# A change to a kernel

A Trainium2 kernel in raw Bass. Each change is traced through the code before it is run; then its result is given, and at the end why.

## The inputs

From the reference program:

~~~python
D_MODEL = 1024
BATCH = 1
SEQ = 256
DEPTH = 2
DEC_BATCH = 8
DEC_SEQ = 1
PAST_LEN = 256
PAGE_SIZE = 128
N_HEADS = 16
HEAD_DIM = D_MODEL // N_HEADS
MOBA_BLOCK = 256
MOBA_TOPK = 3
QUERY_CHUNK = 64
CONV_WIDTH = 31
D_FF = 2816
N_EXPERTS = 8
MOE_TOPK = 2
D_FF_EXPERT = 3584
EXPERT_GROUP = 128
N_ATTN_LAYERS = (DEPTH + 1) // 2
N_CONV_LAYERS = DEPTH // 2
LN_EPS = 1e-5
DEEPNORM_ALPHA = (2 * DEPTH) ** 0.25
DEEPNORM_BETA = (8 * DEPTH) ** -0.25
kernel_name = 'moba_conformer_moe_decoder_step'
~~~

The reference program's inputs, by name, type and shape:

~~~text
x_prompt: float32 [1, 256, 1024]
x_sample: float32 [8, 1, 1024]
cache_k: float32 [1, 20, 128, 16, 64]
cache_v: float32 [1, 20, 128, 16, 64]
state_conv: float32 [1, 8, 30, 1024]
page_table: int32 [8, 2]
c_prompt: float32 [1, 1024]
c_sample: float32 [8, 1024]
ada_w: float32 [2, 1024, 6144]
ada_b: float32 [2, 6144]
ln_g: float32 [2, 2, 1024]
ln_b: float32 [2, 2, 1024]
attn_w_qkv: float32 [1, 1024, 3072]
attn_w_o: float32 [1, 1024, 1024]
conv_w_pw1: float32 [1, 1024, 2048]
conv_b_pw1: float32 [1, 2048]
conv_w_dw: float32 [1, 31, 1024]
conv_b_dw: float32 [1, 1024]
conv_ln_g: float32 [1, 1024]
conv_ln_b: float32 [1, 1024]
conv_w_pw2: float32 [1, 1024, 1024]
conv_b_pw2: float32 [1, 1024]
ffn_w1: float32 [1, 1024, 2816]
ffn_w3: float32 [1, 1024, 2816]
ffn_w2: float32 [1, 2816, 1024]
moe_w_router: float32 [1, 1024, 8]
moe_b_router: float32 [1, 8]
moe_w1: float32 [1, 8, 1024, 3584]
moe_w3: float32 [1, 8, 1024, 3584]
moe_w2: float32 [1, 8, 3584, 1024]
~~~

## The kernel

This version passes the check below. Parts that the changes do not touch are left out, as marked.

~~~python
from contextlib import ExitStack
import concourse.bass as bass
from concourse import mybir
F32 = mybir.dt.float32
F32R = mybir.dt.float32r
I32 = mybir.dt.int32
U32 = mybir.dt.uint32
ALU = mybir.AluOpType
ACT = mybir.ActivationFunctionType
AX = mybir.AxisListType
P = 128
D = 1024
KC = D // P
TP = 256
NS = 8
T = TP + NS
TILES = ((0, 128), (128, 128), (256, NS))
H, HD = 16, 64
PAST = 256
PAGES = PAST // P
# ... lines 21 to 35 left out
RING = 7
SLOTW = 2048
# ... lines 38 to 65 left out
def build(nc, x_prompt, x_sample, cache_k, cache_v, state_conv, page_table, c_prompt, c_sample,
# ... lines 67 to 71 left out
    with ctx:
# ... lines 73 to 75 left out
        def ev(name):
            if name not in sems:
                sems[name] = ctx.enter_context(nc.semaphore(name))
            return sems[name]
        ring = sb("ring", [P, RING, SLOTW])
        xT = sb("xT", [P, KC, T])
        hT = sb("hT", [P, KC, T])
        h_hi = sb("h_hi", [P, KC, T], F32R)
        h_lo = sb("h_lo", [P, KC, T], F32R)
# ... lines 85 to 90 left out
        prm = sb("prm", [P, 512])
        adaT = sb("adaT", [P, 2, 48, 9])
        ident = sb("ident", [P, P])
        ones = sb("ones", [P, P])
        mean_w = sb("mean_w", [P, P])
        before = sb("before", [P, P])
# ... lines 97 to 104 left out
        t8 = sb("t8", [P, KC, NS])
# ... lines 106 to 109 left out
        pages_sb = sb("pages_sb", [1, NS * PAGES], I32)
        arow_sb = sb("arow_sb", [P, 2, 512])
        cT_sb = sb("cT_sb", [P, KC * 32])
        cT = cT_sb[:, :].rearrange("p (c n) -> p c n", n=32)
# ... lines 114 to 118 left out
        def carve(start):
            at = [start]
            def take(n, parts=P):
                a = at[0]
                at[0] += n
                assert at[0] <= arena_end, at[0]
                return arena[0:parts, a:a + n]
# ... lines 126 to 128 left out
        A = carve(0)
# ... lines 130 to 133 left out
        kx_tok = kx.rearrange("p (i n) -> p i n", i=2)
        kx_s = A(D)
# ... lines 136 to 142 left out
        e16 = A(16)
        e8 = A(NS)
        e8T = rstd[0:NS, 0:P]
        slope8 = A(H)
        slope8_c = A(1)
        st_p = A(16)
        ss = A(H, NS)
        t16 = A(H)
# ... lines 151 to 154 left out
        rows = arena[:, r_off:r_off + 512].rearrange("p (i n) -> p i n", i=4)
# ... lines 156 to 231 left out
        y_rows = [ring[:, i, 0:D] for i in range(3)]
        moe.close()
        stream = []
        w_qkv, w_o = attn_w_qkv[0], attn_w_o[0]
        def block(name, w, c0, k0=0, kn=KC, split=True):
            src = w[k0 * P:(k0 + kn) * P, c0:c0 + 256].rearrange("(k p) n -> p k n", p=P)
# ... lines 238 to 256 stand in the diff
        PAGES_AT = ((0, 1), (2, 3), (4,), (5,), (6,), (7,), (), ())
        for c in range(KC):
            if c + 2 < KC:
                qkv_block(KV[c + 2])
            else:
# ... lines 262 to 290 left out
        index = {s[0]: n for n, s in enumerate(stream)}
# ... lines 292 to 294 left out
        split_no = {name: q for q, name in enumerate(splits)}
        used = {}
        freed = {}
        for n, (_n, loads, _who) in enumerate(stream):
            per_pos[n % RING] += 16 * len(loads)
            loaded.append(per_pos[n % RING])
        slot_sem = [ev(f"slot{i}_loaded") for i in range(RING)]
# ... lines 302 to 305 left out
        def slot_of(name, w=256):
            return ring[:, index[name] % RING, :].rearrange("p (k n) -> p k n", n=w)
        def wait_slot(eng, name):
            n = index[name]
            eng.wait_ge(slot_sem[n % RING], loaded[n])
        psum_filled, psum_drained = ev("psum_filled"), ev("psum_drained")
        order = []
# ... lines 313 to 341 left out
        class Steps:
            def __init__(self, eng, sem):
                self.eng, self.sem, self.n, self.open = eng, sem, {}, {}
            def __call__(self, ins, sem=None, by=1):
                sem = self.sem if sem is None else sem
# ... lines 347 to 350 left out
            def add(self, sem, by):
                self.settle()
                self.eng.sem_inc(sem, by)
                self.n[id(sem)] = self.n.get(id(sem), 0) + by
            def reach(self, behind):
                self.eng.wait_ge(self.sem, self.n[id(self.sem)] - behind)
            def settle(self):
                for key, sem in self.open.items():
                    self.eng.wait_ge(sem, self.n[key])
                self.open = {}
            def announce(self, name):
                self.settle()
                self.eng.sem_inc(ev(name), 1)
        @block_.tensor
        def _(pe):
            def group(name):
                n = len(order)
                if n >= NBANK:
                    pe.wait_ge(psum_drained, n - NBANK + 1)
                order.append(name)
                where[name] = n
                return banks[:, n % NBANK, :]
            def filled(ins):
                ins.then_inc(psum_filled, 1)
            def slot_done(name):
                used[index[name]] = (psum_filled, len(order))
            def halves(name, k, m):
                i = (split_no[name] * UNITS + k // 4) % SPLITS
                cols = slice((k % 4) * 256 + m * P, (k % 4) * 256 + (m + 1) * P)
                return w_hi[:, i, cols], w_lo[:, i, cols]
            def wait_split(name):
                pe.wait_ge(ev("w_lo_ready"), UNITS * (split_no[name] + 1))
            def dense(slots, x_hi, x_lo, behind=None):
                for s in slots:
                    wait_split(s)
                    for m in range(2):
                        bk = group((s, m))
                        for k in range(KC):
                            hi, lo = halves(s, k, m)
                            for i, (w, x) in enumerate(((hi, x_hi), (hi, x_lo), (lo, x_hi))):
                                mm = pe.matmul(bk[:, 0:T], w, x[:, k, :], start=(k == 0 and i == 0),
                                               stop=(k == KC - 1 and i == 2))
                        filled(mm)
# ... lines 394 to 410 stand in the diff
                layer, j = pending.pop(0)
                i = layer * 12 + j
                pe.wait_ge(ev("ada_row_kept"), i + 1)
                bk = group(("adaT", layer, j))
                for m in range(4):
                    mm = pe.matmul(bk[:, 9 * m:9 * m + 9], arow[i % 4][:, m * P:(m + 1) * P], fold, start=True, stop=True)
                filled(mm)
            def filler():
                layer, j = todo.pop(0)
# ... lines 420 to 433 left out
            def mean_behind(i, z):
                def behind(s, m):
                    n = behind.n
                    behind.n += 1
                    if n >= 2:
                        mean_chunk(i, z, n - 2)
                behind.n = 0
                return behind
            def norm(i, z, s, rest=(KC - 2, KC - 1), beside=()):
# ... lines 443 to 446 left out
                for part in range(PARTS):
                    pe.wait_ge(ev("ln_squares_ready"), PARTS * i + part + 1)
                    for c in range(KC)[part * KC // PARTS:(part + 1) * KC // PARTS]:
                        mm = pe.matmul(stat2[:, 0:T], mean_w[:, :], s[:, c, :], start=(c == 0), stop=(c == KC - 1))
                mm.then_inc(ev("stats_filled"), 1)
# ... lines 452 to 463 stand in the diff
                mm = pe.transpose(bk[:, 9 * k:9 * k + 9], c_rows[:, k * P:(k + 1) * P], ident[0:9, 0:9])
            filled(mm)
            pe.wait_ge(ev("x_loaded"), 16 * 2)
            for k in range(KC):
                bk = group(("xT", k))
                for i, (t0, tn) in enumerate(TILES):
# ... lines 470 to 483 stand in the diff
            turn("q_s", lambda c: qkT[:, c, TP:T], NS, 2)
            def turn_pair(name, src, g):
                bk = group((name, g))
                for i in range(2):
                    for c in range(2):
                        mm = pe.transpose(bk[:, (2 * i + c) * P:(2 * i + c + 1) * P], src[:, 2 * g + c, i * P:(i + 1) * P], ident[:, :])
                filled(mm)
# ... lines 491 to 564 left out
            for e in range(2):
# ... lines 566 to 577 left out
                for n in range(e, NS, 2):
                    used[index[("V", n)]] = (ev("even_values_used"), 1) if e == 0 else (ev("values_used"), 2)
                if e == 0:
                    attend(KC - 1)
            pe.wait_ge(ev("own_pv_ready"), 1)
            bk = group("attn_s")
            for c in range(KC):
                mm = pe.matmul(bk[:, c * NS:(c + 1) * NS], own_pv[:, c * P:(c + 1) * P], e8, start=True, stop=True)
            filled(mm)
            pe.wait_ge(ev("attn_ready"), 1)
            dense([("wo", j) for j in range(4)], attn_hi, attn_lo, mean_behind(0, zT))
            norm(0, zT, sq, beside=beside_norm[0])
            pe.wait_ge(ev("h_ready"), 2)
            for j in range(FF // 256):
                dense([("f1", j), ("f3", j)], h_hi, h_lo)
                if j == 0:
                    while pending:
                        ada_turn()
            behind = mean_behind(1, zT)
            for cb in range(4):
                two = [group(("f2", cb, m)) for m in range(2)]
                for kb in range(3):
# ... lines 600 to 603 left out
                    for m in range(2):
                        for k in range(min(KC, FM - kb * KC)):
                            hi, lo = halves(name, k, m)
# ... lines 607 to 610 left out
                        if kb == 2:
                            filled(mm)
                    if kb < 2:
                        mm.then_inc(ev("f2_blocks_used"), 1)
                        freed[split_no[name]] = (ev("f2_blocks_used"), 2 * cb + kb + 1)
                    else:
                        freed[split_no[name]] = (psum_filled, len(order))
                        behind(name, 0)
                        behind(name, 1)
            norm(1, zT, sq, beside=beside_norm[1])
            pe.wait_ge(ev("h_ready"), 3)
            def taps(c):
                pe.wait_ge(ev("u_chunk_ready"), c // 2 + 1)
                bk = group(("taps", c))
                for i in range(PE_TAPS):
                    pe.wait_ge(ev("diag_ready"), c * PE_TAPS + i + 1)
                    j = CW - PE_TAPS + i
                    mm = pe.matmul(bk[:, 0:TP], dw_diag[:, (c * PE_TAPS + i) % DIAGS, :], up[:, c, j:j + TP],
                                   start=(i == 0), stop=(i == PE_TAPS - 1))
                    if i < PE_TAPS - 1:
                        mm.then_inc(ev("diag_used"), 1)
                filled(mm)
# ... lines 633 to 651 left out
            turn("u_p", lambda c: up[:, c, TP:TP + CW - 1], CW - 1, 2)
            turn("u_s", lambda c: us[:, c, :, CW - 1], NS, 2)
            norm(2, ydw, sq, beside=beside_norm[2])
            pe.wait_ge(ev("conv_ready"), 2)
            behind = mean_behind(3, zT)
            dense([("p2", 0)], h_hi, h_lo, behind)
            while pending:
                ada_turn()
            dense([("p2", j) for j in range(1, 4)], h_hi, h_lo, behind)
            norm(3, zT, sq)
            pe.wait_ge(ev("h_ready"), 4)
            pe.wait_ge(ev("router_loaded"), 32)
            bk = group("logits")
            for i, (t0, tn) in enumerate(TILES):
                pe.matmul(bk[0:tn, 8 * i:8 * i + 8], ones[0:1, 0:tn], br[:, :], start=True, stop=False)
                for k in range(KC):
                    mm = pe.matmul(bk[0:tn, 8 * i:8 * i + 8], hT[:, k, t0:t0 + tn], wr[:, k, :], start=False, stop=(k == KC - 1))
            filled(mm)
            for i, (t0, tn) in enumerate(TILES):
                turn(("h_tok", i), lambda c: hT[:, c, t0:t0 + tn], tn, 2)
            pe.wait_ge(ev("selected_ready"), 1)
            bk = group("ranks")
# ... lines 674 to 680 left out
            pe.wait_ge(psum_drained, len(order))
            pe.sem_inc(ev("moe_units_used"), WBUF)
# ... lines 683 to 695 left out
            def rows_large(d):
                at, _room = row_places(d)
                pe.wait_ge(ev("large_sel_ready"), 1 if d is None else d + 1)
# ... lines 699 to 704 left out
            def cols_large(d):
                at, room = row_places(d)
                for n in range(2):
                    pe.wait_ge(ev("large_rows_kept"), (0 if d is None else 2 * d) + n + 1)
# ... lines 709 to 733 left out
            def turn_large(w, p):
# ... lines 735 to 741 left out
                if CHUNKS[p][1] == 1:
                    pe.sem_inc(ev("moe_gT_filled"), 1)
            def unit(w, n, x_passes, g_passes):
# ... lines 745 to 747 left out
                hi, lo = w_unit(n)
                if kind == "w2":
# ... lines 750 to 752 left out
                    for t in (2 * part, 2 * part + 1):
                        for b in range(2):
                            c = slice((t % 2) * 1024 + b * 512, (t % 2) * 1024 + (b + 1) * 512)
                            for i, (g, y) in enumerate(g_passes(p, t, hi[:, c], lo[:, c])):
                                mm = pe.matmul(out_b[:, b, :], g, y, start=(p == 0 and t == 0 and i == 0),
                                               stop=(p == NCH - 1 and t == 2 * last + 1 and i == len(g_passes(p, t, hi, lo)) - 1),
                                               skip_group_check=True)
                else:
                    bk = h1_b if kind == "w1" else h3_b
                    width = 512 * wide
# ... lines 763 to 782 left out
            def small(w, first=False):
                for n in range(ES):
                    if n == 0:
                        pe.wait_ge(ev("small_x_ready"), w + 1)
                    if n in (8, 20, 32):
                        pe.wait_ge(ev("moe_h1_kept"), NCH * w + 1 + (8, 20, 32).index(n))
                    if n in (12, 24, 34):
                        pe.wait_ge(ev("moe_h3_kept"), NCH * w + 1 + (12, 24, 34).index(n))
# ... lines 791 to 813 left out
            def large(d, w):
                for n in range(ES):
                    if n == 0:
                        pe.wait_ge(ev("large_x_ready"), 2 * d + 2)
                    if n in (8, 20, 32):
                        pe.wait_ge(ev("moe_h1_kept"), NCH * w + 1 + (8, 20, 32).index(n))
                    if n in (12, 24, 34):
                        pe.wait_ge(ev("moe_h3_kept"), NCH * w + 1 + (12, 24, 34).index(n))
# ... lines 822 to 852 left out
        def _(act):
            def see(name):
                n = where[name]
                act.wait_ge(psum_filled, n + 1)
# ... lines 857 to 859 left out
            def norm(i, z, s):
# ... lines 861 to 865 left out
                act.activation(std[:, :], banks[:, 7, 0:T], ACT.Sqrt, bias=eps_t[:, 0:1]).then_inc(ev("ln_std_ready"), 1)
            def split(name):
                q, n = split_no[name], index[name]
                wait_slot(act, name)
                if q >= AHEAD:
                    act.wait_ge(*freed[q - AHEAD])
                size = stream[n][1][0][1]
                for u in range(UNITS):
                    o, e = u * UW, min((u + 1) * UW, size)
                    act.copy(w_hi[:, (q * UNITS + u) % SPLITS, 0:e - o], ring[:, n % RING, o:e]).then_inc(ev("w_hi_ready"), 1)
            def split_behind(name):
                q = split_no[name] + AHEAD
                if q < len(splits):
                    split(splits[q])
            def operand(i):
                for half in range(2):
                    c = slice(4 * half, 4 * half + 4)
                    act.wait_ge(ev("h_part_ready"), 2 * i + half + 1)
                    act.copy(h_hi[:, c, :], hT[:, c, :]).then_inc(ev("h_hi_ready"), 1)
# ... lines 885 to 892 stand in the diff
                act.copy(dst, src(see(name))).then_inc(ev("act_kept"), 1)
            def exps(c):
                for hh in range(2):
                    act.wait_ge(ev("scores_ready"), 2 * c + hh + 1)
                    for i, cols in enumerate((slice(0, P), slice(P, 384))):
                        k = 2 * hh + i
                        last = act.activation(P_p[:, hh, cols], S_p[:, hh, cols], ACT.Exp, bias=st_p[:, 4 + k:5 + k],
                                              scale=0.125, accum_out=st_p[:, 8 + k:9 + k])
                        last.then_inc(ev("exps_ready"), 1)
            def attend(c):
                for hh in range(2):
                    act.copy(PT_p[:, hh, :], see(("probsT", c, hh))[:, 0:384]).then_inc(ev("probsT_kept"), 1)
            def keep_attention(c):
                act.copy(attn_hi[:, c, 0:TP], see(("attn", c))[:, 0:TP]).then_inc(ev("attn_hi_ready"), 1)
# ... lines 907 to 926 left out
            act.activation(s_self[:, 5:6], s_self[:, 0:1], ACT.Exp, bias=s_self[:, 3:4],
                           scale=0.125).then_inc(ev("sample_exps_ready"), 1)
# ... lines 929 to 938 left out
            for j in range(FF // 256):
# ... lines 940 to 945 left out
                for m in range(2):
                    act.wait_ge(ev("gm_ready"), 2 * j + m + 1)
                    act.copy(g_hi_f[:, 2 * j + m, :], gm[:, m, :]).then_inc(ev("gm_hi_ready"), 1)
# ... lines 949 to 954 left out
            def diagonals(n0, n1):
                for n in range(n0, n1):
                    c, i = divmod(n, PE_TAPS)
                    if n >= DIAGS:
                        cc, ii = divmod(n - DIAGS, PE_TAPS)
                        if ii == PE_TAPS - 1:
                            act.wait_ge(psum_filled, where[("taps", cc)] + 1)
# ... lines 962 to 964 left out
                    act.activation(dw_diag[:, n % DIAGS, :], ident[:, :], ACT.Copy,
                                   scale=prm[:, PRM_DW + j * KC + c:PRM_DW + j * KC + c + 1]).then_inc(ev("diag_ready"), 1)
            for m in range(KC):
# ... lines 968 to 971 left out
                act.activation(sgc[:, m % 2, :], bk[:, 0:T], ACT.Sigmoid,
                               bias=prm[:, PRM_PW1 + KC + m:PRM_PW1 + KC + m + 1]).then_inc(ev("sigmoid_ready"), 1)
# ... lines 974 to 981 left out
            for half in range(2):
                act.wait_ge(ev("conv_normed"), half + 1)
                for c in range(4 * half, 4 * half + 4):
                    last = act.activation(hT[:, c, :], ydw[:, c, :], ACT.Silu, scale=prm[:, PRM_CLG + c:PRM_CLG + c + 1],
                                          bias=prm[:, PRM_CLB + c:PRM_CLB + c + 1])
                    last.then_inc(ev("conv_silu_ready"), 1)
                act.wait_ge(ev("conv_silu_ready"), 4 * half + 4)
                act.copy(h_hi[:, 4 * half:4 * half + 4, :], hT[:, 4 * half:4 * half + 4, :]).then_inc(ev("h_hi_ready"), 1)
# ... lines 990 to 992 left out
            def cast(w, n):
                act.wait_ge(slot_sem[pos_of(n)], w * (16 * ES // RING) + moe_loaded(n))
                act.wait_ge(ev("moe_units_used"), ES * w + n + 1)
                act.copy(w_unit(n)[0], ring[:, pos_of(n), :]).then_inc(ev("moe_hi_ready"), 1)
            act.wait_ge(ev("u_stored"), 32)
            for i, (t0, tn) in enumerate(TILES):
                for half in range(2):
                    bk = see((("h_tok", i), half))
                    cols = slice(half * 512, (half + 1) * 512)
                    act.copy(h_tok_hi[i][0:tn, cols], bk[0:tn, :]).then_inc(ev("h_tok_hi_ready"), 1)
# ... lines 1003 to 1016 left out
            def keep_large(d):
                at, _room = row_places(d)
                for n in range(2):
                    act.wait_ge(ev("large_x_filled"), (0 if d is None else 2 * d) + n + 1)
                    act.copy(x_m[:, n, :, :].rearrange("p k n -> p (k n)"), flat(at[n])).then_inc(ev("large_x_ready"), 1)
            def keep_out(w):
                act.wait_ge(ev("moe_units_used"), ES * w + WBUF + ES)
                act.copy(out_sb, flat(out_b)).then_inc(ev("moe_out_kept"), 1)
            def used(w, n):
                act.wait_ge(ev("moe_units_used"), ES * w + WBUF + n + 1)
            def small(w, first=False):
                for n in range(ES):
# ... lines 1029 to 1036 left out
                    for p, (j, wide) in enumerate(CHUNKS):
                        if n == LAST_W1[p] + WBUF:
# ... lines 1039 to 1041 left out
                            act.copy(h_rows[:, 0, 0:512 * wide], flat(h1_b)[:, 0:512 * wide]).then_inc(ev("moe_h1_kept"), 1)
                        if n == LAST_W3[p] + WBUF:
                            used(w, LAST_W3[p])
                            act.copy(h_rows[:, 1, 0:512 * wide], flat(h3_b)[:, 0:512 * wide]).then_inc(ev("moe_h3_kept"), 1)
# ... lines 1046 to 1056 left out
            def large(d, w):
                for n in range(ES):
# ... lines 1059 to 1061 left out
                    for p, (j, wide) in enumerate(CHUNKS):
# ... lines 1063 to 1066 left out
                        if n == TURN_AT[p] + WBUF:
                            act.wait_ge(ev("moe_gT_filled"), 2 * (NCH * w + p) + 2)
                            act.copy(g_buf[:, p % 2, 0:512 * wide], flat(t_b)[:, 0:512 * wide]).then_inc(ev("moe_g_hi_ready"), 1)
# ... lines 1070 to 1080 left out
            for half in range(2):
                for i, (t0, tn) in enumerate(TILES):
                    act.copy(y_rows[i][0:tn, half * 512:(half + 1) * 512], see(("y", half, i))[0:tn, :]).then_inc(ev("y_tok_ready"), 1)
        @block_.vector
        def _(dve):
            step = Steps(dve, ev("vector_step"))
            settle, announce = step.settle, step.announce
            taken = [0]
            def take(name):
                n = taken[0]
                assert order[n] == name, (order[n], name)
                taken[0] += 1
                dve.wait_ge(psum_filled, n + 1)
                return banks[:, n % NBANK, :]
            def drained(ins, by=1):
                step(ins, psum_drained, by)
            def ada_row(layer, j):
                bk = take(("ada", layer, j))
                drained(dve.tensor_copy(arow[(layer * 12 + j) % 4], bk[:, :]))
                announce("ada_row_kept")
                pending.append((layer, j))
            def ada_turn():
                layer, j = pending.pop(0)
                bk = take(("adaT", layer, j))
                plus = 1.0 if (4 * j // KC) % 3 else 0.0
                bias = prm[:, layer * 48 + 4 * j:layer * 48 + 4 * j + 4].unsqueeze(2).to_broadcast([P, 4, 9])
                drained(dve.scalar_tensor_tensor(adaT[:, layer, 4 * j:4 * j + 4, :], bk[:, 0:36].rearrange("p (m n) -> p m n", n=9),
                                                 plus, bias, ALU.add, ALU.add))
            def filler():
                layer, j = todo.pop(0)
# ... lines 1111 to 1113 left out
            def col(layer, k, c):
                return adaT[:, layer, k * KC + c, 0:1]
            def cols_s(layer, k):
                return adaT[:, layer, k * KC:(k + 1) * KC, 1:9]
            def split(name):
                q, n = split_no[name], index[name]
                size = stream[n][1][0][1]
                for u in range(UNITS):
                    i, o = (q * UNITS + u) % SPLITS, u * UW
                    e = min(o + UW, size)
                    dve.wait_ge(ev("w_hi_ready"), q * UNITS + u + 1)
                    dve.tensor_tensor(w_lo[:, i, 0:e - o], ring[:, n % RING, o:e], w_hi[:, i, 0:e - o].bitcast(F32),
                                      ALU.subtract).then_inc(ev("w_lo_ready"), 1)
            def split_behind(name):
                q = split_no[name] + AHEAD
                if q < len(splits):
                    split(splits[q])
            def low_halves(i, half):
                c = slice(4 * half, 4 * half + 4)
                dve.wait_ge(ev("h_hi_ready"), 2 * i + half + 1)
                step(dve.tensor_tensor(h_lo[:, c, :], hT[:, c, :], h_hi[:, c, :].bitcast(F32), ALU.subtract))
            def modulate(i, layer, k):
                settle()
                for half in range(2):
                    s = slice(4 * half, 4 * half + 4)
                    for c in range(4 * half, 4 * half + 4):
                        step(dve.tensor_scalar(hT[:, c, 0:TP], xT[:, c, 0:TP], col(layer, k + 1, c), col(layer, k, c),
                                               ALU.mult, ALU.add))
                    step(dve.tensor_tensor(t8[:, s, :], xT[:, s, TP:T], cols_s(layer, k + 1)[:, s, :], ALU.mult))
                    settle()
                    step(dve.tensor_tensor(hT[:, s, TP:T], t8[:, s, :], cols_s(layer, k)[:, s, :], ALU.add))
                    announce("h_part_ready")
                for half in range(2):
                    low_halves(i, half)
                announce("h_ready")
            def fuse(g, b, layer, k):
                scale, shift = (adaT[:, layer, kk * KC:(kk + 1) * KC, :] for kk in (k + 1, k))
# ... lines 1151 to 1185 left out
            def rstd_ready(i, z):
# ... lines 1187 to 1189 left out
                for part in range(PARTS):
                    c = slice(part * KC // PARTS, (part + 1) * KC // PARTS)
                    step(dve.tensor_tensor(z[:, c, :], z[:, c, :], mean.unsqueeze(1).to_broadcast([P, KC // PARTS, T]), ALU.subtract),
                         ev("ln_centered"))
                dve.wait_ge(ev("ln_std_ready"), i + 1)
                step(dve.reciprocal(rstd[:, :], std[:, :]))
                settle()
            def affine(z, g, b):
                for c in range(KC):
# ... lines 1199 to 1228 stand in the diff
                split_behind(("qkv", j))
            for half in range(2):
                bk = take(("q_s", half))
                drained(dve.tensor_copy(q_s[:, half * 512:(half + 1) * 512], bk[0:NS, :]))
            announce("q_s_ready")
# ... lines 1234 to 1241 left out
            def scores(c):
                for hh in range(2):
                    bk = take(("qk_scores", c, hh))
                    slope = 2.0 ** (-8.0 * (2 * c + hh + 1) / H)
                    drained(dve.scalar_tensor_tensor(S_p[:, hh, :], dist_p, 8.0 * slope, bk[:, 0:384], ALU.mult, ALU.add))
# ... lines 1247 to 1253 left out
            def sample_scores(c):
# ... lines 1255 to 1257 left out
                for half in range(2):
                    bk = take(("q_all", c, half))
                    drained(dve.tensor_tensor(prod, K[:, :, half * 512:(half + 1) * 512],
# ... lines 1261 to 1275 left out
            def attend(c):
# ... lines 1277 to 1282 left out
                drained(dve.tensor_tensor(attn_lo[:, c, 0:TP], bk[:, 0:TP], attn_hi[:, c, 0:TP].bitcast(F32), ALU.subtract))
            def sample_rows(name, rows_s):
                for half in range(2):
                    bk = take((name, half))
                    drained(dve.tensor_copy(rows_s[:, half * 512:(half + 1) * 512], bk[0:NS, :]))
# ... lines 1288 to 1294 left out
            def sample_max():
                bk = take("self_s")
                drained(dve.tensor_tensor(t16, bk[:, 0:H], e16, ALU.mult))
# ... lines 1298 to 1305 left out
            for n in range(KC):
# ... lines 1307 to 1314 left out
                for i in PAGES_AT[n]:
                    sample_scores(i)
                    if i == NS - 1:
                        dve.sem_inc(ev("sample_scores_ready"), 1)
# ... lines 1319 to 1325 left out
                if n == KC - 2:
# ... lines 1327 to 1329 left out
                    drained(dve.scalar_tensor_tensor(S_s, dist_s, slope8_c, bk[:, 0:PAST], ALU.mult, ALU.add))
# ... lines 1331 to 1408 left out
            def tap(j, c):
                ins = dve.scalar_tensor_tensor(ydw[:, c, 0:TP], up[:, c, j:j + TP], w_dw(j, c), ydw[:, c, 0:TP], ALU.mult, ALU.add)
# ... lines 1411 to 1419 left out
            for j in range(4):
                pair = (2 * j, 2 * j + 1)
                ba = [take((("p1", j), m)) for m in range(2)]
                for m in range(2):
# ... lines 1424 to 1426 left out
                    bias = prm[:, PRM_PW1 + c:PRM_PW1 + c + 1]
# ... lines 1428 to 1487 left out
            def lower(w, n):
                dve.wait_ge(ev("moe_hi_ready"), ES * w + n + 1)
                hi, lo = w_unit(n)
# ... lines 1491 to 1638 left out
            def small(w, first=False):
                for n in range(ES):
# ... lines 1641 to 1659 left out
                    for p, (j, wide) in enumerate(CHUNKS):
# ... lines 1661 to 1665 left out
                        if n == min(TURN_AT[p] + WBUF + 1, ES - 2):
                            dve.wait_ge(ev("moe_g_hi_ready"), NCH * w + p + 1)
                            g = g_buf[:, p % 2, 0:512 * wide].rearrange("p (t s n) -> p t s n", s=2, n=SMALL)
                            dve.tensor_tensor(g[:, :, 1, :], g_cols[:, 0:256 * wide].rearrange("p (t n) -> p t n", n=SMALL),
                                              g[:, :, 0, :].bitcast(F32), ALU.subtract).then_inc(ev("moe_g_lo_ready"), 1)
            def large(d, w):
                for n in range(ES):
# ... lines 1673 to 1688 left out
                    for p, (j, wide) in enumerate(CHUNKS):
                        rows = h_rows[:, 0, 0:512 * wide]
                        if n == LAST_W3[p] + WBUF:
                            dve.wait_ge(ev("moe_units_used"), ES * w + WBUF + LAST_W3[p] + 1)
                            dve.wait_ge(ev("moe_h1_kept"), NCH * w + p + 1)
                            dve.tensor_tensor(rows, rows, flat(h3_b)[:, 0:512 * wide], ALU.mult).then_inc(ev("moe_h3_kept"), 1)
                        if n == min(TURN_AT[p] + WBUF + 1, ES - 2):
                            dve.wait_ge(ev("moe_g_hi_ready"), NCH * w + p + 1)
                            dve.tensor_tensor(g_buf[:, p % 2, 1024:1024 + 512 * wide], flat(t_b)[:, 0:512 * wide],
                                              g_buf[:, p % 2, 0:512 * wide].bitcast(F32), ALU.subtract).then_inc(ev("moe_g_lo_ready"), 1)
# ... lines 1699 to 1710 left out
            for half in range(2):
# ... lines 1712 to 1714 left out
                for c in range(4 * half, 4 * half + 4):
                    g, b = PRM_LNG + 3 * KC + c, PRM_LNB + 3 * KC + c
                    step(dve.tensor_scalar(xT[:, c, :], zT[:, c, :], prm[:, g:g + 1], prm[:, b:b + 1], ALU.mult, ALU.add))
                announce("y_ready")
        @block_.sync
# ... lines 1720 to 1726 stand in the diff
                    (rows[0:32, 1, :], ln_b.rearrange("l s (c p) -> (l s c) p", p=P)),
                    (rows[32:48, 1, :], conv_b_pw1.rearrange("l (c p) -> (l c) p", p=P)),
                    (rows[48:56, 1, :], conv_b_dw.rearrange("l (c p) -> (l c) p", p=P)),
                    (rows[56:64, 1, :], conv_ln_g.rearrange("l (c p) -> (l c) p", p=P)),
                    (rows[64:72, 1, :], conv_ln_b.rearrange("l (c p) -> (l c) p", p=P)),
                    (rows[72:80, 1, :], conv_b_pw2.rearrange("l (c p) -> (l c) p", p=P)),
# ... lines 1733 to 1740 stand in the diff
                if n >= RING:
                    name, _loads, who = stream[n - RING]
                    if who == "dve":
                        sp.wait_ge(ev("key_slots_used"), name[1] + 1)
                    elif who == "split":
                        sp.wait_ge(ev("w_lo_ready"), UNITS * (split_no[name] + 1))
                    else:
# ... lines 1748 to 1753 stand in the diff
                        dst = ring[:, n % RING, at:at + width].rearrange("p (k n) -> p k n", k=kn)
                    else:
                        seq, g = page
                        if (seq, g) not in phys_of:
                            sp.wait_ge(ev("pages_loaded"), 16)
                            i = seq * PAGES + g
                            phys_of[seq, g] = sp.value_load(pages_sb[0:1, i:i + 1], min_val=0, max_val=src.shape[0] - 1)
                        phys = phys_of[seq, g]
                        dst = ring[:, n % RING, at:at + width]
                        src = src[bass.ds(phys, 1)].rearrange("o s h d -> (o s) (h d)")
                    sp.dma_start(dst, src).then_inc(slot_sem[n % RING], 16)
            def expert_load(e, s):
                kind, p, part = EXPERT_SLOTS[s]
                j, wide = CHUNKS[p]
                if kind == "w2":
                    f0 = j * 512 + part * 256
                    src = moe_w2[0][bass.ds(e, 1), f0:f0 + 256, :].rearrange("o (k p) n -> p (o k) n", p=P)
                else:
                    w = moe_w1 if kind == "w1" else moe_w3
                    rows = SLOTW // (512 * wide) * P
                    src = w[0][bass.ds(e, 1), part * rows:(part + 1) * rows, j * 512:(j + wide) * 512].rearrange("o (k p) n -> p (o k) n", p=P)
                dst = ring[:, pos_of(s), :].rearrange("p (k n) -> p k n", n=src.shape[-1])
                sp.dma_start(dst, src).then_inc(slot_sem[pos_of(s)], 16)
            def expert(e, w, s):
                sp.wait_ge(ev("moe_lo_ready"), ES * w + s - RING + 1)
# ... lines 1779 to 1785 left out
            sp.wait_ge(ev("moe_list_ready"), 1)
# ... lines 1787 to 1793 left out
            for half in range(2):
                cols = slice(half * 512, (half + 1) * 512)
                for i, (t0, tn) in enumerate(TILES):
                    sp.wait_ge(ev("y_tok_ready"), 3 * half + i + 1)
                    dst = y_prompt[0, t0:t0 + tn, cols] if i < 2 else y_sample[:, 0, cols]
                    sp.dma_start(dst, y_rows[i][0:tn, cols]).then_inc(ev("y_stored"), 16)
            sp.wait_ge(ev("y_stored"), 16 * 6)
        @block_.gpsimd
        def _(pool):
            step = Steps(pool, ev("pool_step"))
            def do(ins):
                step(ins)
                step.settle()
# ... lines 1807 to 1812 stand in the diff
            do(pool.affine_select(out=before[:, :], in_=before[:, :], compare_op=ALU.is_gt, fill=0.0,
                                  base=0, pattern=[[1, P]], channel_multiplier=-1))
            do(pool.iota(iota_slot[:, :], pattern=[[1, P]], base=0, channel_multiplier=0, allow_small_or_imprecise_dtypes=True))
            do(pool.iota(iota_e[:, :], pattern=[[1, NE]], base=0, channel_multiplier=0, allow_small_or_imprecise_dtypes=True))
            do(pool.iota(iota_place[:, :], pattern=[[1, LIST]], base=0, channel_multiplier=0, allow_small_or_imprecise_dtypes=True))
# ... lines 1818 to 1842 left out
            pool.sem_inc(ev("constants_ready"), 1)
            def store(dst, src, name="kv_stored"):
                pool.dma_start(dst, src).then_inc(ev(name), 16)
# ... lines 1846 to 1869 left out
            pool.sem_inc(ev("moe_constants_ready"), 1)
# ... lines 1871 to 1880 left out
def kernel(**inputs):
# ... lines 1882 to 1887 left out
    for name in _INS:
        a = _np.ascontiguousarray(inputs[name])
        arrays[f"in_{name}_dram"] = a
        args.append(nc.dram_tensor(f"in_{name}_dram", a.shape, _mybir.dt.from_np(a.dtype), kind="ExternalInput").ap())
    for i, (shape, dtype) in enumerate(_OUTS):
        dt = _mybir.dt.from_np(_np.dtype(dtype))
        args.append(nc.dram_tensor(f"out_{i}_dram", shape, dt, kind="ExternalOutput").ap())
# ... lines 1895 to 1897 left out
~~~

## The check

Each version is built for the chip and then run in the instruction-level simulator with its race detector on. The run must end, and the outputs must be finite and agree with the reference within bounds. A version can fail by a data race, a semaphore race, a deadlock, NaN or inf, wrong values, a read of memory that it has not written, or a refusal by the build. The simulator fills memory that was never written with NaN and refuses most reads of bytes that still belong to an earlier tile.

## Change 1, to the kernel above

~~~diff
--- before.py
+++ after.py
@@ -238,19 +238,22 @@
             stream.append((name, [(0, kn * 256, kn, src, None)], "split" if split else "pe"))
         def ada(layer, j):
             for half in range(2):
-                block(("ada", layer, j, half), ada_w[layer], j * 512 + half * 256, split=False)
+                src = ada_w[layer][half * 512:(half + 1) * 512, j * 512:(j + 1) * 512].rearrange("(k p) n -> p k n", p=P)
+                stream.append((("ada", layer, j, half), [(0, SLOTW, 4, src, None)], "pe"))
         def pages(name, cache, n, consumer):
             stream.append((name, [(g * D, D, 1, cache, (n, g)) for g in range(PAGES)], consumer))
         fillers = [(0, j) for j in range(4, 12)] + [(1, j) for j in range(12)]
         beside_norm = [fillers[KC + 4 * i:KC + 4 * i + 4] for i in range(3)]
-        for j in range(4):
-            ada(0, j)
         def qkv_block(j):
             block(("qkv", j), w_qkv, j * 256)
         def wo_block(j):
             block(("wo", j), w_o, j * 256)
         KV = [4 + i // 2 + 4 * (i % 2) for i in range(KC)]
-        for j in range(4):
+        for j in range(3):
+            ada(0, j)
+        qkv_block(0)
+        ada(0, 3)
+        for j in range(1, 4):
             qkv_block(j)
         qkv_block(KV[0])
         qkv_block(KV[1])
@@ -394,17 +397,42 @@
                         if behind is not None:
                             behind(s, m)
                     freed[split_no[s]] = (psum_filled, len(order))
+            def dense_first(s, stage, at, behind=None, low_at=None):
+                low_at = low_at or at
+                wait_split(s)
+                two = [group((s, m)) for m in range(2)]
+                for k in range(KC):
+                    pe.wait_ge(ev(stage + "_hi_ready"), at(k))
+                    for m in range(2):
+                        hi, lo = halves(s, k, m)
+                        pe.matmul(two[m][:, 0:T], hi, h_hi[:, k, :], start=(k == 0), stop=False, skip_group_check=True)
+                        pe.matmul(two[m][:, 0:T], lo, h_hi[:, k, :], start=False, stop=False, skip_group_check=True)
+                for m in range(2):
+                    for k in range(KC):
+                        if m == 0:
+                            pe.wait_ge(ev(stage + "_lo_ready"), low_at(k))
+                        hi, _lo = halves(s, k, m)
+                        mm = pe.matmul(two[m][:, 0:T], hi, h_lo[:, k, :], start=False, stop=(k == KC - 1), skip_group_check=True)
+                    filled(mm)
+                    if behind is not None:
+                        behind(s, m)
+                freed[split_no[s]] = (psum_filled, len(order))
             pending = []
+            ada_first_half = [0]
             def ada_rows(layer, j):
                 bk = group(("ada", layer, j))
                 for half in range(2):
                     name = ("ada", layer, j, half)
                     wait_slot(pe, name)
-                    for k in range(KC):
-                        r = slice(32 * (k % 4), 32 * (k % 4) + 32)
-                        mm = pe.matmul(bk[r, half * 256:(half + 1) * 256], cT[:, k, :], slot_of(name)[:, k, :],
-                                       start=(k < 4), stop=(k >= 4), skip_group_check=True)
-                    slot_done(name)
+                    for k in range(4):
+                        mm = pe.matmul(bk[32 * k:32 * k + 32, :], cT[:, 4 * half + k, :], slot_of(name, 512)[:, k, :],
+                                       start=(half == 0), stop=(half == 1), skip_group_check=True)
+                    if half == 0:
+                        mm.then_inc(ev("ada_first_half_used"), 1)
+                        ada_first_half[0] += 1
+                        used[index[name]] = (ev("ada_first_half_used"), ada_first_half[0])
+                    else:
+                        slot_done(name)
                 filled(mm)
                 pending.append((layer, j))
             def ada_turn():
@@ -452,12 +480,7 @@
                 for f in beside[1:]:
                     ada_rows(*f)
             stat, stat2 = banks[:, 6, :], banks[:, 7, :]
-            pe.wait_ge(ev("constants_ready"), 1)
-            pe.wait_ge(ev("params_loaded"), 16 * 10)
-            bk = group("prm")
-            for i, r in enumerate((128, 80, 128, 120)):
-                mm = pe.transpose(bk[:, i * P:i * P + r], rows[0:r, i, :], ident[0:r, 0:r])
-            filled(mm)
+            pe.wait_ge(ev("ident_ready"), 1)
             pe.wait_ge(ev("silu_c_ready"), 1)
             bk = group("cT")
             for k in range(KC):
@@ -470,14 +493,21 @@
                     src = kx_tok[:, i, k * P:(k + 1) * P] if i < 2 else kx_s[0:NS, k * P:(k + 1) * P]
                     mm = pe.transpose(bk[:, t0:t0 + tn], src, ident[0:tn, 0:tn])
                 filled(mm)
+            pe.wait_ge(ev("params_loaded"), 16 * 10)
+            bk = group("prm")
+            for i, r in enumerate((128, 80, 128, 120)):
+                mm = pe.transpose(bk[:, i * P:i * P + r], rows[0:r, i, :], ident[0:r, 0:r])
+            filled(mm)
             pe.wait_ge(ev("cT_ready"), 1)
             for j in range(4):
                 ada_rows(0, j)
                 if len(pending) > 1:
+                    if j == 1:
+                        pe.wait_ge(ev("constants_ready"), 1)
                     ada_turn()
             ada_turn()
-            pe.wait_ge(ev("h_ready"), 1)
-            dense([("qkv", j) for j in range(4)], h_hi, h_lo)
+            dense_first(("qkv", 0), "qkv_x", lambda k: k // 4 * 5 + 2 + k % 4, low_at=lambda k: k // 4 + 1)
+            dense([("qkv", j) for j in range(1, 4)], h_hi, h_lo)
             def kept(name):
                 pe.wait_ge(psum_drained, where[name] + 1)
             kept((("qkv", 3), 1))
@@ -885,8 +915,16 @@
             act.wait_ge(ev("c_loaded"), 32)
             act.activation(c_rows, c_rows, ACT.Silu).then_inc(ev("silu_c_ready"), 1)
             split(("qkv", 0))
+            for half in range(2):
+                act.wait_ge(ev("first_modulation_ready"), half + 1)
+                for c in range(4 * half, 4 * half + 4):
+                    act.activation(h_hi[:, c, 0:TP], xT[:, c, 0:TP], ACT.Identity, bias=adaT[:, 0, c, 0:1],
+                                   scale=adaT[:, 0, KC + c, 0:1]).then_inc(ev("qkv_x_hi_ready"), 1)
+                    if c % 4 == 0:
+                        h = slice(4 * half, 4 * half + 4)
+                        act.wait_ge(ev("first_samples_ready"), half + 1)
+                        act.copy(h_hi[:, h, TP:T], hT[:, h, TP:T]).then_inc(ev("qkv_x_hi_ready"), 1)
             split(("qkv", 1))
-            operand(0)
             for j in range(4):
                 split_behind(("qkv", j))
             def keep(name, dst, src):
@@ -1199,30 +1237,46 @@
                     step(dve.tensor_scalar(xT[:, c, :], z[:, c, :], prm[:, g + c:g + c + 1], prm[:, b + c:b + c + 1],
                                            ALU.mult, ALU.add))
                 announce("ln_done")
-            dve.wait_ge(ev("constants_ready"), 1)
-            bk = take("prm")
-            step(dve.tensor_copy(prm[:, 0:208], bk[:, 0:208]))
-            drained(dve.tensor_copy(prm[:, 256:504], bk[:, 256:504]))
-            step(dve.tensor_tensor(t16, e16, slope8, ALU.mult))
-            settle()
-            step(dve.tensor_reduce(slope8_c, t16, AX.X, ALU.add))
+            step(dve.memset(cT, 0.0))
+            settle()
             bk = take("cT")
-            step(dve.memset(cT, 0.0))
-            settle()
             drained(dve.tensor_copy(cT[:, :, 0:9], bk[:, 0:72].rearrange("p (c n) -> p c n", n=9)))
             announce("cT_ready")
             for k in range(KC):
                 bk = take(("xT", k))
                 drained(dve.tensor_copy(xT[:, k, :], bk[:, 0:T]))
+            bk = take("prm")
+            step(dve.tensor_copy(prm[:, 0:208], bk[:, 0:208]))
+            drained(dve.tensor_copy(prm[:, 256:504], bk[:, 256:504]))
+            settle()
+            def first_modulation(half):
+                announce("first_modulation_ready")
+                s = slice(4 * half, 4 * half + 4)
+                step(dve.tensor_tensor(t8[:, s, :], xT[:, s, TP:T], cols_s(0, 1)[:, s, :], ALU.mult))
+                settle()
+                step(dve.tensor_tensor(hT[:, s, TP:T], t8[:, s, :], cols_s(0, 0)[:, s, :], ALU.add), ev("first_samples_ready"))
+                for c in range(4 * half, 4 * half + 4):
+                    step(dve.tensor_scalar(hT[:, c, 0:TP], xT[:, c, 0:TP], col(0, 1, c), col(0, 0, c), ALU.mult, ALU.add))
             pending = []
             for j in range(4):
+                if j == 3:
+                    split(("qkv", 0))
                 ada_row(0, j)
                 if len(pending) > 1:
                     ada_turn()
+            first_modulation(0)
             ada_turn()
-            split(("qkv", 0))
-            modulate(0, 0, 0)
+            first_modulation(1)
+            settle()
+            for half in range(2):
+                s = slice(4 * half, 4 * half + 4)
+                dve.wait_ge(ev("qkv_x_hi_ready"), 5 * half + 5)
+                step(dve.tensor_tensor(h_lo[:, s, :], hT[:, s, :], h_hi[:, s, :].bitcast(F32), ALU.subtract), ev("qkv_x_lo_ready"))
             split(("qkv", 1))
+            dve.wait_ge(ev("constants_ready"), 1)
+            step(dve.tensor_tensor(t16, e16, slope8, ALU.mult))
+            settle()
+            step(dve.tensor_reduce(slope8_c, t16, AX.X, ALU.add))
             for j in range(4):
                 for m in range(2):
                     drained(dve.tensor_copy(qkT[:, 2 * j + m, :], take((("qkv", j), m))[:, 0:T]))
@@ -1720,7 +1774,15 @@
         def _(sp):
             sp.dma_start(c_rows[0:1, :], c_prompt).then_inc(ev("c_loaded"), 16)
             sp.dma_start(c_rows[1:9, :], c_sample).then_inc(ev("c_loaded"), 16)
-            sp.dma_start(pages_sb[:, :], page_table.rearrange("(o n) g -> o (n g)", o=1)).then_inc(ev("pages_loaded"), 16)
+            def stream_loads(n):
+                _name, loads, _who = stream[n]
+                for at, width, kn, src, _page in loads:
+                    dst = ring[:, n % RING, at:at + width].rearrange("p (k n) -> p k n", k=kn)
+                    sp.dma_start(dst, src).then_inc(slot_sem[n % RING], 16)
+            stream_loads(0)
+            sp.dma_start(kx_tok, x_prompt[0].rearrange("(i p) d -> p i d", p=P)).then_inc(ev("x_loaded"), 16)
+            sp.dma_start(kx_s[0:NS, :], x_sample[:, 0, :]).then_inc(ev("x_loaded"), 16)
+            stream_loads(1)
             for dst, src in (
                     (rows[0:96, 0, :], ada_b.rearrange("l (r p) -> (l r) p", p=P)),
                     (rows[96:128, 0, :], ln_g.rearrange("l s (c p) -> (l s c) p", p=P)),
@@ -1733,8 +1795,9 @@
                     (rows[0:128, 2, :], conv_w_dw.rearrange("l j (c p) -> (l j c) p", p=P)[0:128, :]),
                     (rows[0:120, 3, :], conv_w_dw.rearrange("l j (c p) -> (l j c) p", p=P)[128:248, :])):
                 sp.dma_start(dst, src).then_inc(ev("params_loaded"), 16)
-            sp.dma_start(kx_tok, x_prompt[0].rearrange("(i p) d -> p i d", p=P)).then_inc(ev("x_loaded"), 16)
-            sp.dma_start(kx_s[0:NS, :], x_sample[:, 0, :]).then_inc(ev("x_loaded"), 16)
+            for n in range(2, RING):
+                stream_loads(n)
+            sp.dma_start(pages_sb[:, :], page_table.rearrange("(o n) g -> o (n g)", o=1)).then_inc(ev("pages_loaded"), 16)
             sp.dma_start(wr[:, :, :], moe_w_router[0].rearrange("(k p) e -> p k e", p=P)).then_inc(ev("router_loaded"), 16)
             sp.dma_start(br[:, :], moe_b_router).then_inc(ev("router_loaded"), 16)
             def ring_free(n):
@@ -1748,6 +1811,8 @@
                         sp.wait_ge(*used[n - RING])
             phys_of = {}
             for n, (_name, loads, _who) in enumerate(stream):
+                if n < RING:
+                    continue
                 ring_free(n)
                 for at, width, kn, src, page in loads:
                     if page is None:
@@ -1807,6 +1872,7 @@
             do(pool.memset(ident[:, :], 0.0))
             do(pool.affine_select(out=ident[:, :], in_=ident[:, :], compare_op=ALU.not_equal, fill=1.0,
                                   base=0, pattern=[[-1, P]], channel_multiplier=1))
+            pool.sem_inc(ev("ident_ready"), 1)
             do(pool.memset(ones[:, :], 1.0))
             do(pool.memset(mean_w[:, :], 1.0 / D))
             do(pool.memset(before[:, :], 1.0))
~~~

### Trace

1. The diff, hunk by hunk.
 - Stream: `ada` now loads 4 K-chunks by 512 columns per half. `qkv_block(0)` moves between `ada(0, 2)` and `ada(0, 3)`.
 - PE: new `dense_first` (banks, `qkv_x_hi_ready`, `qkv_x_lo_ready`). `ada_rows` is re-split, with new semaphore `ada_first_half_used`.
 - PE start: `ident_ready` is waited on first, the `prm` group moves after `xT`, and `constants_ready` moves to j = 1. The wait `h_ready` 1 goes.
 - ACT: `operand(0)` is replaced by Identity activations into `h_hi`.
 - DVE: the start is reordered, `first_modulation` is added, and `modulate(0, 0, 0)` is removed.
 - SP: the first seven ring loads are issued by `stream_loads`; x and pages are reordered; the main loop skips n < RING.
 - Pool: `ident_ready` is added.

2. Ada shapes. `(0, SLOTW, 4, src, None)` gives dst `[128, 4, 512]`, and src is 512 rows by 512 columns, so `[128, 4, 512]`. These match. The matmul writes `bk[32 * k:32 * k + 32, :]`, which is 512 fp32 or one bank, in quadrant k. `start=(half == 0)` clears only that bank and quadrant (the Trainium skill's PSUM page: the zero region is bank × written quadrants). Half 1 then accumulates once in each quadrant. cT chunk 4*half+k covers rows 0..1023. The values hold.

3. Ring. n = 0..5 are ada 0..2, n = 6 is qkv 0, n = 7, 8 are ada 3, and n = 9 is qkv 1. n = 7 reuses slot 0 after `used[0] = (ada_first_half_used, 1)`, incremented on the last matmul of half 0. n = 8 waits for `psum_filled` from ada (0,0). n = 13 reuses slot 6 after `w_lo_ready` reaches UNITS. Could SP block before qkv 0 arrives? No: n = 6 is in `range(2, RING)`, issued with no ring wait. Loads 0..6 each go out once, because of `if n < RING: continue`.

4. Group order. PE: cT 0, xT 1..8, prm 9, ada0 10, ada1 11, adaT0 12, ada2 13, adaT1 14, ada3 15, adaT2 16, adaT3 17, qkv0 18 and 19. DVE takes cT, xT, prm, then the same ada sequence, then qkv. The `take` assertion holds. Neither of the two banks opened by `dense_first` is needed by the other, and each group waits for its drain count.

5. Constants. Is `fold` read before it is written? The first `ada_turn` is at j = 1, behind `pe.wait_ge(ev("constants_ready"), 1)`. `ident` is settled by `do` before `ident_ready`. `e16, slope8` is read after DVE's own `constants_ready` wait. These close.

6. First modulation. After the DVE loop, turns 0, 1 and 2 are done. Half 0 needs shift chunks 0..3 (turn 0) and scale chunks 8..11 (turn 2). `announce` settles before incrementing. Half 1 needs turns 1 and 3, and comes after the last `ada_turn()`. While ACT reads chunks 0..3 and 8..11, turn 3 writes 12..15, which is disjoint.

7. Counts on `qkv_x_hi_ready`. ACT gives 1 for c = 0, 2 for the sample copy, and 3, 4, 5 for c = 1..3; half 1 gives 6..10. `at(k)`: k = 0 → 2, k = 3 → 5, k = 4 → 7, k = 7 → 10. Each covers its chunk and the samples. DVE waits for 5 and 10 and gives `qkv_x_lo_ready` 1 and 2; `low_at` is 1 for k < 4 and 2 after. ACT's fused result may differ from DVE's in rounding, but `h_lo` is hT minus the actual `h_hi`, so the sum stays right.

8. Which waits went with the removed blocks? `modulate(0, 0, 0)` ran `announce("h_part_ready")` twice and `announce("h_ready")` once. `operand(0)` gave `h_hi_ready` two increments. The new code increments none of these three: `first_modulation` announces `first_modulation_ready`, the sample add goes to `first_samples_ready`, and ACT increments `qkv_x_hi_ready`.

9. Are the later thresholds lowered? No hunk does so. After `norm(0, ...)`, PE still executes `pe.wait_ge(ev("h_ready"), 2)`, later 3 and 4. `operand(i)` still waits `h_part_ready` at `2 * i + half + 1`, and `low_halves(i, half)` still waits `h_hi_ready` at `2 * i + half + 1`.

10. Counts by hand, for the first normalisation:
 - Before: `h_ready` was 1 from qkv and became 2 when the feed-forward operand was ready.
 - After: that same announcement brings it to 1. The next one prepares the operand of the conv stage, guarded by the wait for 3, and depends on feed-forward results that PE produces only after its wait for 2.
 - Likewise `operand(1)` asks for `h_part_ready` 3. The two announcements that formerly were 3 and 4 are now 1 and 2, so its half 0 never starts.
 - DVE's `low_halves(1, 0)` needs `h_hi_ready` 3, which ACT cannot give.

11. Could an unseen line supply the missing increments? The calls after the first norm are left out, but the diff leaves them unchanged. If spare `h_ready` increments had existed, the old wait for 2 would have been met before its data were ready. The passing version therefore needed the first-stage increment as part of the count. The shortfall is not hidden slack.

12. Anything earlier? `freed[0]` is set at the end of `dense_first` to `psum_filled` after both groups are filled, so ACT's `split_behind(("qkv", 0))` is served. `h_hi` is first rewritten in the later stage. The `rows` and `kx_tok` reads are drained before the announcements that follow. No race or unwritten read was found in the qkv stage.

13. Weighing. The start is consistently rewired. The fault is the lost first counts of `h_part_ready`, `h_hi_ready` and `h_ready`, whose later absolute thresholds remain. It happens on every schedule, at the first operand after normalisation 0: ACT waits for `h_part_ready` 3, DVE for `h_hi_ready` 3 and PE for `h_ready` 2, with none able to move. The forecast is a deadlock.

Verdict before the run: it deadlocks (chance of passing: 3 in 100).

### Result

The version deadlocked.

~~~text
DeadlockException: Deadlock detected!
simulate(): machine quiescent with 14 timeline(s) still parked — deadlock:
  Core 0: DVE waits for ACT, ACT waits for DVE.
  The program has branches, so an instruction said to be still to come may never run.
  Core 0: DVE is stuck at I-9011 (TensorTensor, kernel.py:1172): h_hi_ready (Sem183) is 0 and must be >= 3. ACT I-6732 (TensorCopy, kernel.py:914) would add 1, but ACT is stuck at it; 5 more instructions would add to it.
  Core 0: ACT is stuck at I-6732 (TensorCopy, kernel.py:914): h_part_ready (Sem182) is 1 and mu
~~~

## Trying a fix

Step 10 found it. DVE's `h_hi_ready` is 0 where `low_halves(1, 0)` needs 3. ACT's `h_part_ready` is 1; the message is cut before its threshold, which `operand(1)` sets at 3. The repair tried here restores two counts of each and one of `h_ready`.

~~~diff
--- before.py
+++ after.py
@@ -925,4 +925,5 @@
                         act.wait_ge(ev("first_samples_ready"), half + 1)
                         act.copy(h_hi[:, h, TP:T], hT[:, h, TP:T]).then_inc(ev("qkv_x_hi_ready"), 1)
+            act.sem_inc(ev("h_hi_ready"), 2)
             split(("qkv", 1))
             for j in range(4):
@@ -1273,4 +1274,6 @@
                 dve.wait_ge(ev("qkv_x_hi_ready"), 5 * half + 5)
                 step(dve.tensor_tensor(h_lo[:, s, :], hT[:, s, :], h_hi[:, s, :].bitcast(F32), ALU.subtract), ev("qkv_x_lo_ready"))
+            dve.sem_inc(ev("h_part_ready"), 2)
+            announce("h_ready")
             split(("qkv", 1))
             dve.wait_ge(ev("constants_ready"), 1)
~~~

The added counts restore 2, 2 and 1 before the later stages, so every unchanged threshold again names its own stage, left-out lines included. Each semaphore is raised by the same engine as its later printed increments, and the printed first-stage waits use the new `qkv_x` names, so no data wait opens early. The remaining risk is a race or wrong value after the first normalisation, which the deadlock hid. That risk looks small. Chance of passing: 87 in 100.

The patched version passed the check.

The run confirms that the three added lines together remove the deadlock (not run on a chip). It does not test them singly. The patch cures the fault: the later waits get their missing counts. `announce("h_ready")` also makes DVE settle before `split(("qkv", 1))`. Not every printed first-stage wait uses a `qkv_x` name: ACT waits on `first_modulation_ready` and `first_samples_ready`. These too are separate from the three restored semaphores, so the added counts open none of them. The forecast's "left-out lines included" is a guess at unseen waits. Lowering the later thresholds, as in `2 * i + half - 1`, is another place to mend.

## Why change 1 failed

The deciding rule, from the code, is that a cumulative threshold counts every increment made so far, whichever stage made it. Before the change, `modulate(0, 0, 0)` and `operand(0)` supplied the first counts that the later formulas include. A chip would hang too: the Trainium skill's page on debugging hangs lists unsatisfiable semaphore waits as a cause.

The trace in hindsight. The forecast was right, by the true cause. Steps 8 to 10 decided it by listing the removed increments and comparing them with the surviving thresholds. Step 10 numbers the later `h_part_ready` announcements 1 and 2; in this run only the first was made before DVE stopped in `low_halves`. ACT's block at 3 stands either way. The other counts recompute correctly, including the `qkv_x_hi_ready` values up to 10. Step 11 reasoned around left-out calls; the message shows no spare increments of `h_part_ready` or `h_hi_ready` before the stall, while `h_ready` is not in its printed part. The patched version only adds counts and the settle inside `announce`, and its pass supports the closures of steps 2 to 7 and 12 in the simulator; it settles nothing there about the chip.

To carry over. When a change moves the first stage of a cumulatively counted handshake to new semaphores, list every increment the removed block made and recompute every later absolute threshold on each of those semaphores, on all waiting engines.
